# A change to a kernel

A Trainium2 kernel in Tile. Each change is traced through the code before it is run; then its result is given, and at the end why.

## The inputs

From the reference program:

~~~python
D_MODEL = 1024
BATCH = 1
SEQ = 256
DEPTH = 2
GRID_W = 64
CTX_LEN = 256
EPS = 1e-6
ROPE_THETA = 10000.0
Q_BLOCK = 128
LRU_WIDTH = 512
LRU_BLOCKS = 8
LRU_BLOCK = LRU_WIDTH // LRU_BLOCKS
CONV_W = 4
LRU_C = 8.0
MLA_HEADS = 8
MLA_Q_RANK = 256
MLA_KV_RANK = 128
MLA_NOPE = 64
MLA_ROPE = 32
MLA_V = 64
MLA_SCALE = (MLA_NOPE + MLA_ROPE) ** -0.5
GQA_HEADS = 8
GQA_KV_HEADS = 2
GQA_GROUP = GQA_HEADS // GQA_KV_HEADS
GQA_DIM = 64
GQA_SCALE = GQA_DIM ** -0.5
N_BRANCH = 3
BRANCH_W = 512
N_GROUPS = 4
EXPERTS_PER_GROUP = 8
N_EXPERTS = N_GROUPS * EXPERTS_PER_GROUP
TOP_K = 2
D_EXPERT = 256
KV_SIZES = (LRU_WIDTH, MLA_KV_RANK, MLA_ROPE, GQA_KV_HEADS * GQA_DIM, GQA_KV_HEADS * GQA_DIM)
Q_SIZES = (LRU_WIDTH, MLA_Q_RANK, GQA_HEADS * GQA_DIM, N_BRANCH * D_MODEL)
KV_SIDE = LRU_WIDTH + MLA_KV_RANK + MLA_ROPE + 2 * GQA_KV_HEADS * GQA_DIM
D_IN = KV_SIDE + LRU_WIDTH + MLA_Q_RANK + GQA_HEADS * GQA_DIM + N_BRANCH * D_MODEL
~~~

The reference program's inputs, by name, type and shape:

~~~text
x: float32 [1, 256, 1024]
c: float32 [1, 1024]
ctx: float32 [1, 256, 1024]
c_ctx: float32 [1024]
w_mod: float32 [2, 1024, 6144]
b_mod: float32 [2, 6144]
g_mix: float32 [2, 1024]
g_ffn: float32 [2, 1024]
w_in: float32 [2, 1024, 5280]
conv_w: float32 [2, 4, 512]
conv_b: float32 [2, 512]
lru_wa: float32 [2, 2, 8, 64, 64]
lru_ba: float32 [2, 2, 512]
lru_wi: float32 [2, 2, 8, 64, 64]
lru_bi: float32 [2, 2, 512]
lru_lambda: float32 [2, 2, 512]
mla_gq: float32 [2, 256]
mla_wuq: float32 [2, 256, 768]
mla_gkv: float32 [2, 128]
mla_wukv: float32 [2, 128, 1024]
gqa_gq: float32 [2, 64]
gqa_gk: float32 [2, 64]
w_branch: float32 [2, 3, 512, 1024]
w_out: float32 [2, 1024, 1024]
moe_wg: float32 [2, 1024, 4]
moe_bg: float32 [2, 4]
moe_we: float32 [2, 1024, 32]
moe_be: float32 [2, 32]
moe_w1: float32 [2, 32, 1024, 256]
moe_w3: float32 [2, 32, 1024, 256]
moe_w2: float32 [2, 32, 256, 1024]
g_final: float32 [1024]
~~~

## The kernel

This version passes the check below. Parts that the changes do not touch are left out, as marked.

~~~python
import math
import numpy as np
import concourse.bass as bass
import concourse.tile as tile
from concourse import mybir
F32 = mybir.dt.float32
F32R = mybir.dt.float32r
BF16 = mybir.dt.bfloat16
I32 = mybir.dt.int32
AF = mybir.ActivationFunctionType
ALU = mybir.AluOpType
AX = mybir.AxisListType.X
PSUM = bass.MemoryType.PSUM
D, SEQ, CTX, DEPTH = 1024, 256, 256, 2
EPS = 1e-6
CAP = 64
NE = 32
W_BLOCKS = [(0, 256), (256, 256), (512, 160), (672, 256), (928, 256), (1184, 256),
            (1440, 256), (1696, 256), (1952, 256)] + [(2208 + 256 * i, 256) for i in range(12)]
W_OFF = {}
_o = 0
for _c, _n in W_BLOCKS:
    W_OFF[_c] = (_o, _n)
    _o += 8 * _n
CI, CPM, CPG, CON, COH, CTR, CRT, CIO, CSL = 0, 128, 256, 384, 416, 448, 576, 1600, 1856
NC = 1872 + 32
SGM, SGF, SCW, SCB, SBA, SBI, SLM, SGQ, SGKV, SHQ, SHK, SBM, SBR, SWR = (
    0, 8, 16, 32, 36, 44, 52, 60, 62, 63, 64, 65, 113, 114)
NS = 114 + 8 * 36
class Net:
    def __init__(self, tc, ap, dbg=None):
        self.tc, self.nc, self.ap, self.dbg = tc, tc.nc, ap, dbg or {}
        self.fallback, self.nw, self.na = True, 3, (19, 20)
        self.wcnt = 0
        self.nb1 = 16
        self.nxs, self.nxm, self.npre = (2, 7), ((2, 2, 6), (2, 1, 4)), (2, 7)
    def ps(self, tag, shape=(128, 512), dt=F32, name=None):
        return self.pp.tile(list(shape), dt, tag=tag, name=name or "ps_" + tag)
    def tiny(self, shape, dt=F32, name="ty"):
        return self.ty.tile(list(shape), dt, name=name)
    def tiny1(self, shape, dt=F32, name="ty"):
        return self.ty1.tile(list(shape), dt, name=name)
    def dump(self, name, ap):
        if name in self.dbg:
            self.nc.sync.dma_start(self.dbg[name], ap)
    def mark(self, name, ins):
        if hasattr(self, "marks"):
            self.marks.append((name, ins.ins.name))
    def dumpi(self, name, i, ap):
        if name in self.dbg:
            self.nc.sync.dma_start(self.dbg[name][:, i, :], ap)
    def wblock(self, src, shape):
        pool, n, tag = self.ring[self.wcnt % len(self.ring)]
        self.wcnt += 1
        return self.wfill(pool.tile([128, 2048], F32, tag=tag, name="wblk", bufs=n), src, shape)
    def wfill(self, t, src, shape):
        n = int(np.prod(shape))
        v = t[:, :n]
        if len(shape) == 2:
            v = v.rearrange("p (a b) -> p a b", b=shape[1])
        elif len(shape) == 3:
            v = v.rearrange("p (a b c) -> p a b c", b=shape[1], c=shape[2])
        if src is not None:
            self.nc.sync.dma_start(v if len(src.shape) == len(v.shape) else t[:, :n], src)
        return v
    def win(self, l, c):
        off, n = W_OFF[c]
        return self.wblock(self.ap["w_in"][l, :, off:off + 8 * n].rearrange("p (k c) -> p k c", c=n), (8, n))
    def rsqrt(self, out, ms, shape):
        v = self.nc.vector
        y, t = out, self.tiny(shape, name="nt")
        v.tensor_scalar(y.bitcast(I32), ms.bitcast(I32), -0.5, 1597463007.0, op0=ALU.mult, op1=ALU.add)
        for _ in range(3):
            v.tensor_tensor(t, y, y, op=ALU.mult)
            v.scalar_tensor_tensor(t, t, -0.5, ms, op0=ALU.mult, op1=ALU.mult)
            v.scalar_tensor_tensor(y, t, 1.5, y, op0=ALU.add, op1=ALU.mult)
    def bcast_rows(self, ps, cols):
        for t, c in enumerate(cols):
            self.nc.tensor.transpose(ps[:, 128 * t:128 * t + 128], c, self.ident)
    def stat(self, p, j, off, T, n=1):
        sq = self.sqp.tile([128, 512], F32, tag="sq", name="sq")
        self.nc.scalar.activation(sq[:, :T], self.xT[:, j, off:off + T], AF.Square)
        if j % n == 0:
            self.sqs = []
        self.sqs.append(sq)
        if j % n == n - 1:
            for i, sq in enumerate(self.sqs):
                q = (j - n + 1 + i) % 4
                self.nc.tensor.matmul(p[32 * q:32 * q + 32, :T], self.ones32, sq[:, :T], start=j < 4, stop=j >= 4)
    def stat_add(self, p, j, off, T):
        nc = self.nc
        sq = self.rows() if j == 0 else self.sqp.tile([128, 512], F32, tag="sq", name="sq")
        nc.scalar.activation(sq[:, :T], self.xT[:, j, off:off + T], AF.Square)
        if j == 0:
            self.ssum = sq
        elif j < 7:
            self.gtt(self.ssum[:, :T], self.ssum[:, :T], sq[:, :T], ALU.add)
        else:
            for t in range(T // 128):
                for i, q in enumerate((self.ssum, sq)):
                    nc.tensor.matmul(p[:, t:t + 1], q[:, 128 * t:128 * t + 128], self.ones32[:, :1],
                                     start=i == 0, stop=i == 1)
    def rows(self):
        return self.sqp.tile([128, 512], F32, tag="rows", name="rows")
    def row_sums(self, rows, T):
        nc, TT = self.nc, T // 128
        pc = self.ps("t", (128, 4, 128))
        for t in range(TT):
            nc.tensor.transpose(pc[:, t, :], rows[:, 128 * t:128 * t + 128], self.ident)
        ss = self.tiny([128, TT], name="ss")
        nc.vector.reduce_sum(ss, pc[:, :TT, :].rearrange("p t (c r) -> p t c r", r=32)[:, :, :, 0], axis=AX)
        return ss
    def rstd(self, ss, T):
        TT = T // 128
        ms = self.tiny([128, TT], name="ms")
        self.nc.vector.tensor_scalar(ms, ss[:, :TT], 1.0 / D, EPS, op0=ALU.mult, op1=ALU.add)
        r = self.tiny([128, TT], name="rs")
        self.rsqrt(r, ms, [128, TT])
        return r
    def rstd_b(self, r, T):
        pb = self.ps("m")
        self.bcast_rows(pb, [r[:, t:t + 1].to_broadcast([128, 128]) for t in range(T // 128)])
        return pb
    def norm(self, pb, off, T, G, SH, j, out):
        nc = self.nc
        for s in range(T // 256):
            r = 1 - s if T == 512 else 0
            c = slice(256 * s, 256 * s + 256)
            nc.vector.scalar_tensor_tensor(out[:, c], self.xT[:, j, off:off + T][:, c], G[:, j, r:r + 1], pb[:, c],
                                           op0=ALU.mult, op1=ALU.mult)
            nc.scalar.activation(out[:, c], out[:, c], AF.Identity, bias=SH[:, j, r:r + 1])
    def norm_split(self, pb, G, SH, j, hi, lo):
        nc = self.nc
        t = self.sqp.tile([128, 512], F32, tag="sq", name="hf")
# ... lines 135 to 144 left out
        if j % 2 == 0:
            self.split(t, hi, lo, nc.gpsimd)
    def split(self, src, hi, lo, eng=None):
        self.nc.scalar.activation(hi, src, AF.Copy)
        if eng is None:
            self.nc.vector.tensor_tensor(lo, src, hi.bitcast(F32), op=ALU.subtract)
        else:
            self.gtt(lo, src, hi.bitcast(F32), ALU.subtract)
    def gtt(self, out, a, b, op):
        self.nc.gpsimd.tensor_tensor(out, a, b, op=op)
    def gcopy(self, out, a):
        self.nc.gpsimd.tensor_scalar(out, a, 1.0, None, op0=ALU.mult)
    def wsplit(self, w, c0, nk, m=128, eng=None):
        parts = []
        for k0 in range(0, nk, 4):
            t = self.mx.tile([128, 2, 4, 128], F32R, tag="sp", name="spl")
            hi, lo = t[:, 0, :, :m], t[:, 1, :, :m]
            self.split(w[:, k0:k0 + 4, c0:c0 + m], hi, lo, eng)
            parts += [(hi[:, k], lo[:, k]) for k in range(4)]
        return parts
    def dense(self, p, w, x, cs, first=True, last=True, mark=None):
        nk = len(x)
        for k in range(nk):
            (hi, lo), (xh, xl) = w[k], x[k]
            i = self.nc.tensor.matmul(p, hi, xh[:, cs], start=first and k == 0, stop=False)
            if k == 0 and mark:
                self.mark(mark, i)
            self.nc.tensor.matmul(p, hi, xl[:, cs], start=False, stop=False)
            self.nc.tensor.matmul(p, lo, xh[:, cs], start=False, stop=last and k == nk - 1)
    def gr(self, tag, name, dt=F32, shape=(128, 512)):
        return self.mx.tile(list(shape), dt, tag=tag, name=name)
    def gl(self, tag, name, dt=F32):
        return self.mx.tile([128, self.Tq], dt, tag="b" if tag == "a" and self.Tq == 256 else tag, name=name)
    def mod_steps(self, l, b):
        st = {}
        def step(k):
            if k == 0:
                st["p"] = self.ps("d")
            p = st["p"]
            w = self.pre.pop(0) if self.pre and (l, b) == (1, 1) else self.wblock(self.mod_src(l, b, k), (2048,))
            for c in range(4):
                self.nc.tensor.matmul(p[32 * c:32 * c + 32, :], self.csil[:, k, :], w[:, 512 * c:512 * c + 512],
                                      start=k == 0, stop=k == 7)
            if k == 7:
                self.mod_end(l, b, p)
        return [lambda k=k: step(k) for k in range(8)]
    def mod_src(self, l, b, k):
        return self.ap["w_mod"][l, 128 * k:128 * k + 128, 2048 * b:2048 * b + 2048]
    def mod_first(self, l):
        nc, st = self.nc, {}
        def step(h, k2):
# ... lines 196 to 226 left out
            m = self.sqp.tile([128, 512], F32, tag="rows", name="mrow")
# ... lines 228 to 240 left out
    def mod_end(self, l, b, p):
        nc = self.nc
        m = self.sqp.tile([128, 512], F32, tag="rows", name="mrow")
        nc.vector.tensor_copy(m, p)
        pt = self.ps("t", (128, 4, 128))
# ... lines 246 to 248 left out
        src = pt.rearrange("p j (c q) -> p c j q", q=32)
# ... lines 250 to 252 left out
        M, sm = self.modT[l], self.small[l]
# ... lines 254 to 260 left out
    def router_cols(self, l):
        nc, v = self.nc, self.nc.vector
        M, sm = self.modT[l], self.small[l]
# ... lines 264 to 274 left out
        v.tensor_copy(self.rrow[l], p[:, :, :36])
    def gain(self, sc, g):
        for r in range(2):
            self.nc.vector.scalar_tensor_tensor(sc[:, :, r], sc[:, :, r], 1.0, g, op0=ALU.add, op1=ALU.mult)
    def proj(self, tag, w, c0, m, cs, hT, mark=None, xs=None):
        p = self.ps(tag)
        self.dense(p[:m, cs], self.wsplit(w, c0, 8, m), hT, xs or cs, mark=mark)
        return p
    def mixer(self, l, pb):
        nc, tc = self.nc, self.tc
        v, s, g = nc.vector, nc.scalar, nc.gpsimd
        sm, M = self.small[l], self.modT[l]
# ... lines 287 to 289 left out
        L, A, Z = slice(lo, 512), slice(0, 512), slice(0, Tq)
# ... lines 291 to 301 left out
        def xsplit(kh, i):
            return self.wsplit(w[i // 2][:, 4 * kh:4 * kh + 4], 128 * (i % 2), 4)
# ... lines 304 to 310 left out
        def domods(n):
            for _ in range(min(n, len(mods))):
                mods.pop(0)()
        bd = []
        for i in range(4):
            t = self.mx.tile([128, 4, 128], F32, tag="z" if full else "a", name="bd")
# ... lines 317 to 319 left out
        ps = [self.ps("acc"), self.ps("acc"), self.ps("s"), self.ps("s")]
# ... lines 321 to 338 left out
        wuq = self.mx.tile([128, 2, 768], F32, tag="wuq", name="wuq")
        nc.sync.dma_start(wuq, ap["mla_wuq"][l].rearrange("(k p) c -> p k c", p=128))
        wukv = self.mx.tile([128, 1024], F32, tag="wukv", name="wukv")
# ... lines 342 to 344 left out
        def lru(i2):
            A_, G_ = {}, {}
            T = self.gr("lt", "lt", F32, (128, 4, 512))
# ... lines 348 to 381 left out
        def sq_of(p, cs):
            q = self.sqp.tile([128, 512], F32, tag="sq", name="sqn")
            s.activation(q[:, cs], p[:, cs], AF.Square)
            return q
        def tok_major(rows, parts):
            pc = self.ps("t", (128, 4, 128))
            for t in range(4):
                n = parts(t)
                if n:
                    nc.tensor.transpose(pc[:, t, :n], rows[:n, 128 * t:128 * t + 128], self.ident[:n, :n])
            return pc
        def rope_in(x, n, perm, cs, sn, eng):
            pr = self.ps("m")
            nc.tensor.matmul(pr[:n, :256], perm[:n, :n], x[:n], start=True, stop=True)
            a = self.sqp.tile([128, 512], F32, tag="sq", name="ra")
            v.tensor_tensor(a[:n, :256], pr[:n, :256], sn[:n], op=ALU.mult)
            if eng is v:
                v.tensor_tensor(x[:n], x[:n], cs[:n], op=ALU.mult)
            else:
                self.gtt(x[:n], x[:n], cs[:n], ALU.mult)
            v.tensor_tensor(x[:n], x[:n], a[:n, :256], op=ALU.add)
# ... lines 403 to 409 left out
        rows = self.sqp.tile([128, 512], F32, tag="rows", name="rows")
# ... lines 411 to 439 left out
        def gates(i2):
            w = self.win(l, 928 + 256 * i2)
            for i in (2 * i2, 2 * i2 + 1):
                p = self.proj("acc", w, 128 * (i % 2), 128, L, hT)
                a, x = self.gl("z", "ga"), self.gl("gt", "gx")
                s.activation(x, p[:, L], AF.Copy)
                s.activation(a, p[:, L], AF.Square, scale=0.044715 ** 0.5)
                v.scalar_tensor_tensor(a, a, 1.0, x, op0=ALU.add, op1=ALU.mult)
                s.activation(a, a, AF.Tanh, scale=0.7978845608028654)
                v.scalar_tensor_tensor(a, a, 1.0, x, op0=ALU.add, op1=ALU.mult)
                gel.append(a)
# ... lines 451 to 465 left out
        st = {}
# ... lines 467 to 475 left out
            pp = self.ps("acc")
# ... lines 477 to 487 left out
        def softmax(pS, n, rs):
            nb = self.tiny([128, 1], name="nb")
            v.reduce_max(nb, pS[:, :n], axis=AX, negate=True)
            v.tensor_tensor(nb, nb, rs, op=ALU.mult)
            P = self.gr("a", "P")
            sm_ = self.tiny([128, 1], name="sm")
            s.activation(P[:, :n], pS[:, :n], AF.Exp, bias=nb, scale=rs, accum_out=sm_)
            r = self.tiny([128, 1], name="r")
            v.reciprocal(r, sm_)
            v.tensor_scalar(P[:, :n], P[:, :n], r, None, op0=ALU.mult)
            return P
        def attend(qk, vcols, po, rs):
            for st in range(t0 // 2, 2):
# ... lines 501 to 510 left out
                for c2 in range(nk // 256):
                    PT = []
# ... lines 513 to 527 left out
        def y_split(ys):
            out = []
            for i in range(4):
                hi, lw = self.gl("y", "yh", F32R), self.gl("y", "yl", F32R)
                self.split(ys[:, i], hi, lw)
                out.append((hi, lw))
            return out
        steps = [(0, j) for j in range(8)]
        def fill(y, n):
            for _ in range(n):
                b, j = steps.pop(0)
                merge(b, j, y)
                domods(-(-len(mods) // (24 - 8 * b - j)))
# ... lines 541 to 547 left out
        for i in range(4):
# ... lines 549 to 555 left out
            V = self.gr("a", "V", F32, (128, 4, 128))
# ... lines 557 to 561 left out
            QT = [self.gl("a", "QT") for _ in range(2)]
            KT = KTs[i % 2]
# ... lines 564 to 570 left out
            p2 = self.ps("m")
            nc.tensor.matmul(p2, wukv[:, 128 * i:128 * i + 128], ckv, start=True, stop=True)
            for hh in range(2):
                v.tensor_copy(KT[hh][0:64, :], p2[64 * hh:64 * hh + 64, :])
# ... lines 575 to 585 left out
        pa = self.ps("m")
        nc.tensor.matmul(pa[0:32, :], self.onesh, q, start=True, stop=True)
        rows = self.sqp.tile([128, 512], F32, tag="rows", name="rows")
        v.tensor_copy(rows[:32, :], pa[:32, :])
        pc = tok_major(rows, lambda t: 32)
        ms = self.tiny([128, 4, 2], name="kms")
        v.tensor_scalar(ms, pc[:, :, 0:2], 1.0 / 64, EPS, op0=ALU.mult, op1=ALU.add)
# ... lines 593 to 596 left out
        gvT = self.gr("a", "gvT")
        s.activation(gvT, p, AF.Copy)
        pb = self.ps("m")
        for t in range(4):
            for hh in range(2):
                nc.tensor.matmul(pb[64 * hh:64 * hh + 64, 128 * t:128 * t + 128],
                                 krs[:, t, hh:hh + 1].to_broadcast([128, 64]), self.ident, start=True, stop=True)
        v.tensor_tensor(gk, gk, pb, op=ALU.mult)
        kh, kl = [[self.gr("a", "gk" + n, F32R) for _ in range(2)] for n in "hl"]
        for kv in range(2):
            r, o = slice(64 * kv, 64 * kv + 64), slice(64 - 64 * kv, 128 - 64 * kv)
            self.split(gk[r], kh[kv][r], kl[kv][r])
            s.activation(kh[kv][o], gk[r], AF.Copy)
            self.gcopy(kl[kv][o], kl[kv][r].bitcast(F32))
        gq = []
        pa = self.ps("m")
        for i in range(4):
# ... lines 614 to 617 left out
            x = self.gl("a", "gq")
            s.activation(x, p[:, L], AF.Identity, scale=self.gqs[l][:, 2:3])
            nc.tensor.matmul(pa[32 * i:32 * i + 32, L], self.onesh, q[:, L], start=True, stop=True)
            gq.append(x)
        rows = self.sqp.tile([128, 512], F32, tag="rows", name="rows")
        v.tensor_copy(rows[:, L], pa[:, L])
        pc = tok_major(rows, lambda t: 128 if t >= t0 else 0)
        ms = self.tiny([128, 4, 8], name="qms")
        v.tensor_scalar(ms[:, t0:].rearrange("p t (c r) -> p t c r", r=2),
# ... lines 627 to 631 left out
        for t in range(4):
            nc.tensor.transpose(pv_[:, t, :], gvT[:, 128 * t:128 * t + 128], self.ident)
        gv = self.gr("a", "gv", F32, (128, 4, 128))
        s.activation(gv, pv_, AF.Copy)
        for i in range(4):
            rope_in(gq[i][:, Tq - 256:], 128, self.permG, self.cosG, self.sinG, g)
        steps += [(1, j) for j in range(8)]
        y2 = self.gr("lt", "y2", F32, (128, 4, Tq))
        for i in range(4):
            po = self.ps("o")
            kv = i // 2
            qk = []
            for hh in range(2):
                q = self.gl("a", "qs", F32R)
                r, o = slice(64 * hh, 64 * hh + 64), slice(64 - 64 * hh, 128 - 64 * hh)
                self.split(gq[i][r], q[r], q[o])
                qk.append([(q, kh[kv]), (q[r], kl[kv][r])])
            attend(qk, lambda c, hh: gv[:, c, 64 * kv:64 * kv + 64], po, lambda t, hh: qrs[:, t, 2 * i + hh:2 * i + hh + 1])
            v.tensor_copy(y2[:, i], po[:, L])
            fill(y1, 2)
        y2 = y_split(y2)
        self.ma_end()
        steps += [(2, j) for j in range(8)]
        fill(y2, 8)
        domods(99)
        T2 = 512 if l == 0 else 256
        x2 = 512 - T2
        pst, prt = self.ps("m"), self.ps("o")
        def tail(j):
            self.stat_add(pst, j, x2, T2)
            if j % 2 == 0:
                return
            for r in range(T2 // 256):
                for i in range(2):
                    nc.tensor.matmul(prt[64 * i:64 * i + 36, 256 * r:256 * r + 256],
                                     self.wrg[l][:, 1 - r if T2 == 512 else 0, j - 1 + i, :],
                                     self.xT[:, j - 1 + i, x2 + 256 * r:x2 + 256 * r + 256], start=j + r == 1,
                                     stop=j == 7, skip_group_check=True)
        for j in range(8):
            if j % 2 == 0:
                w = self.wblock(ap["w_out"][l, :, 2048 * (j // 2):2048 * (j // 2) + 2048]
                                .rearrange("p (k c) -> p k c", c=256), (8, 256))
# ... lines 674 to 679 left out
        tail(7)
        return pst, prt
    def eblock(self, l, i):
        e, n = 2 * (i // 6) + i % 2, i % 6 // 2
        if n < 2:
            return self.ap["moe_w13"][l, e, n], (4, 2, 256)
        return self.ap["moe_w2"][l, e].rearrange("(p k) f -> p k f", k=2), (2, 1024)
    def preload(self, l):
        i = len(self.pre)
        if i < self.npre[l]:
            t = self.wx.tile([128, 2048], F32, tag="wx", name="wblk", bufs=self.nxs[l])
            src = self.eblock(l, i) if l else (self.mod_src(1, 1, i), (2048,))
            self.pre.append(self.wfill(t, *src))
    def residual(self, j, p, plo, T, xlo, G):
        for s in range(T // 256):
            x = self.xT[:, j, xlo + 256 * s:xlo + 256 * s + 256]
            r = 1 if xlo + 256 * s < 256 else 0
            self.nc.vector.scalar_tensor_tensor(x, p[:, plo + 256 * s:plo + 256 * s + 256], G[:, j, r:r + 1], x,
                                                op0=ALU.mult, op1=ALU.add)
    def route(self, l, p, rs, T):
        nc = self.nc
        v, s, g = nc.vector, nc.scalar, nc.gpsimd
        TT = T // 128
        lt = self.sqp.tile([128, 512], F32, tag="rows", name="lgT")
        self.nc.gpsimd.memset(lt[:100, :T], 0.0)
        for i in range(2):
            s.activation(lt[64 * i:64 * i + 36, :T], p[64 * i:64 * i + 36, :T], AF.Copy)
        pt = self.ps("t", (128, 4, 128))
        for t in range(TT):
            nc.tensor.matmul(pt[:, t, :36], lt[:100, 128 * t:128 * t + 128], self.fold[:100], start=True, stop=True)
        Lg = self.tiny1([128, TT, 36], name="Lg")
        for t in range(TT):
            r = (1 if t < 2 else 0) if T == 512 else 0
            v.scalar_tensor_tensor(Lg[:, t, :], pt[:, t, :36], rs[:, t:t + 1], self.rrow[l][:, r, :],
                                   op0=ALU.mult, op1=ALU.add)
        gl, el = Lg[:, :, 0:4], Lg[:, :, 4:36].rearrange("p t (g e) -> p t g e", e=8)
        def b(x, n):
            return x[:, :, None].to_broadcast([128, TT, n])
        def b8(x):
            return x[:, :, :, None].to_broadcast([128, TT, 4, 8])
        gm = self.tiny1([128, TT], name="gm")
        v.reduce_max(gm, gl, axis=AX)
        m1 = self.tiny1([128, TT, 4], name="m1")
        v.reduce_max(m1, el, axis=AX)
        gd = self.tiny1([128, TT, 4], name="gd")
        v.tensor_tensor(gd, gl, b(gm, 4), op=ALU.subtract)
        d1 = self.tiny1([128, TT, 4, 8], name="d1")
        v.tensor_tensor(d1, el, b8(m1), op=ALU.subtract)
        goh = self.tiny1([128, TT, 4], name="goh")
        v.scalar_tensor_tensor(goh, gd, 0.0, self.down[:, :4][:, None, :].to_broadcast([128, TT, 4]),
                               op0=ALU.is_ge, op1=ALU.mult)
        d8 = self.down[:, None, :32].to_broadcast([128, TT, 32])
        fl = lambda x: x.rearrange("p t g e -> p t (g e)")
        oh1 = self.tiny1([128, TT, 4, 8], name="oh1")
# ... lines 734 to 760 left out
        ek = self.mo.tile([128, 2, TT], F32, tag="ek", name="ek")
        e64 = self.down[:, 64:96][:, None, :].to_broadcast([128, TT, 32])
        for k, o in enumerate((oh1, d1)):
            o = fl(o)
            v.tensor_tensor(o, Mk[:, k], e64, op=ALU.mult)
            v.reduce_sum(ek[:, k, :], o, axis=AX)
        rk = self.mo.tile([128, 2, TT], F32, tag="rk", name="rk")
        v.tensor_tensor(Mk, Mk, pr[:, None, :TT, :].to_broadcast([128, 2, TT, 32]), op=ALU.mult)
        v.reduce_sum(rk, Mk, axis=AX)
        kp = self.mo.tile([128, 4, TT], F32, tag="kp", name="kp")
        self.slots(kp, ek, rk, T, True)
        mc = self.tiny1([128, 1], name="mc")
        v.reduce_max(mc, pr[:, TT, :], axis=AX)
        v.tensor_scalar(mc, mc, float(CAP - 1), 1.0 / CAP, op0=ALU.add, op1=ALU.mult)
        mci = self.mo.tile([128, 1], I32, tag="mci", name="mci")
        v.tensor_scalar(mci, mc, -0.498, None, op0=ALU.add)
        ge = self.tiny1([128, TT, 4], name="ge")
        s.activation(ge, gd, AF.Exp)
# ... lines 779 to 788 left out
        v.reciprocal(den, den)
        v.tensor_tensor(kp[:, 2, :], pg, den, op=ALU.mult)
        v.tensor_tensor(kp[:, 3, :], kp[:, 2, :], e2, op=ALU.mult)
        return kp, ek, rk, mci
    def slots(self, kp, ek, rk, T, first=False):
        TT = T // 128
        v = self.nc.vector
        c = self.tiny([128, 2, TT], name="kc")
        v.tensor_scalar(c, rk, float(CAP), -1e6, op0=ALU.is_ge, op1=ALU.mult)
        if not first:
            a = self.tiny([128, 2, TT], name="ka")
            v.tensor_scalar(a, rk, 0.0, -1e6, op0=ALU.is_lt, op1=ALU.mult)
            v.tensor_tensor(c, c, a, op=ALU.add)
        v.tensor_tensor(kp[:, 0:2, :], rk, ek, op=ALU.add)
        v.tensor_tensor(kp[:, 0:2, :], kp[:, 0:2, :], c, op=ALU.add)
    def key_rows(self, kp, T):
        kr = self.mo.tile([128, 4, T], F32, tag="krow", name="krow")
        for i in range(4):
            p = self.ps("t")
            self.bcast_rows(p, [kp[:, i, t:t + 1].to_broadcast([128, 128]) for t in range(T // 128)])
            self.nc.scalar.activation(kr[:, i, :T], p[:, :T], AF.Copy)
        return kr
    def experts(self, l, T, xlo, hh, kp):
        nc = self.nc
        v, s, g = nc.vector, nc.scalar, nc.gpsimd
        TT = T // 128
        GF = self.modT[l][:, 40:48, :]
        ap = self.ap
        XG, W, H, CB, OB = {}, {}, {}, {}, {}
        def load(P):
            bs = [self.pre.pop(0) if self.pre else self.wblock(*self.eblock(l, i)) for i in range(6 * P, 6 * P + 6)]
            W[P] = [bs[0:2], bs[2:4], bs[4:6]]
        def gather(q):
# ... lines 822 to 825 left out
            G = self.mo.tile([128, TT, 256], F32R, tag="G", name="G", bufs=1)
# ... lines 827 to 830 left out
            xg = self.mo.tile([128, 8, 256], F32, tag="xg", name="xg", bufs=self.nxg)
            for j2 in range(4):
                p = self.ps("acc", (128, 2, 256))
# ... lines 834 to 843 left out
        def combiner(P):
            sid = self.sid[:, P:P + 1]
            Cp = self.mo.tile([128, T], F32R, tag="C", name="C", bufs=4)
# ... lines 847 to 850 left out
            for k in range(2):
                junk = self.sqp.tile([128, 512], F32, tag="sq", name="junk")
# ... lines 853 to 857 left out
        def up(P):
            combiner(P)
            xg, ws = XG[P // 2], W[P]
            ph = self.ps("s", (128, 2, 256))
            for k in range(8):
                for i in range(2):
                    c0 = 128 * (P % 2) + 64 * i
                    ii = nc.tensor.matmul(ph[64 * i:64 * i + 64], xg[:, k, c0:c0 + 64], ws[k // 4][i][:, k % 4],
                                          start=k == 0, stop=k == 7)
                    if k + i == 0:
                        self.mark(f"P{P}", ii)
            th = self.mo.tile([128, 256], F32, tag="th", name="th", bufs=2)
            s.activation(th, ph[:, 0, :], AF.Tanh, scale=0.5)
            v.scalar_tensor_tensor(th, th, 1.0, ph[:, 0, :], op0=ALU.add, op1=ALU.mult)
            he = self.mo.tile([128, 256], F32, tag="he", name="he", bufs=2)
            v.scalar_tensor_tensor(he, th, CB[P][1], ph[:, 1, :], op0=ALU.mult, op1=ALU.mult)
            H[P] = he
        def down(P):
            he, ws = H.pop(P), W.pop(P)
            pt = self.ps("t", (128, 2, 128))
            hv = he.rearrange("p (f k) -> p k f", k=2)
            for k in range(2):
                nc.tensor.transpose(pt[:, k, :], hv[:, k, :], self.ident)
            hT = self.mo.tile([128, 2, 128], F32, tag="heT", name="heT", bufs=2)
            v.tensor_copy(hT, pt)
            ob = [self.mo.tile([128, 1024], F32R, tag="ob", name="ob", bufs=self.nob) for _ in range(2)]
            for half in range(2):
                po = self.ps("o" if half == 0 else "m")
                for k in range(2):
                    for i in range(2):
                        nc.tensor.matmul(po[64 * i:64 * i + 64, :], hT[:, k, 64 * i:64 * i + 64],
                                         ws[2][i][:, k, 512 * half:512 * half + 512], start=k == 0, stop=k == 1)
                cs = slice(512 * half, 512 * half + 512)
                self.split(po, ob[0][:, cs], ob[1][:, cs])
            OB[P] = ob
        def combine(Ps, tail=None):
            o, c = [OB.pop(P) for P in Ps], [CB.pop(P) for P in Ps]
            m = 2 * len(Ps)
            for j in range(8):
                p = self.ps("acc")
                for n in range(m):
                    nc.tensor.matmul(p[:, :T], o[n // 2][n % 2][:, 128 * j:128 * j + 128], c[n // 2][0][:, :T],
                                     start=n == 0, stop=n == m - 1)
                self.residual(j, p, 0, T, xlo, GF)
                if tail:
                    tail(j)
        for P in range(16):
            load(P)
            q = P // 2
            if P == 0:
                gather(0)
                krow = self.key_rows(kp, T)
            if P == 15:
                combine((12, 13))
# ... lines 912 to 919 left out
                down(P - 1)
                gather(q + 1)
        down(15)
        tail, end = self.moe_end(l)
        combine((14, 15), tail)
        end()
    def moe_end(self, l):
        nc = self.nc
        v, s = nc.vector, nc.scalar
        if l < DEPTH - 1:
            p = self.ps("m")
            return lambda j: self.stat(p, j, 0, 512, 2), lambda: v.tensor_copy(self.nrow, p)
        ps = [[self.ps("s"), self.ps("s")], [self.ps("o"), self.ps("m")]]
        def tail(j):
            for t in range(2):
                nc.tensor.transpose(ps[t][j // 4][:, 128 * (j % 4):128 * (j % 4) + 128],
                                    self.xT[:, j, 256 + 128 * t:384 + 128 * t], self.ident)
        def end():
            ss = self.tiny([128, 2, 2], name="fss")
            for t in range(2):
                for h in range(2):
                    sq = self.sqp.tile([128, 512], F32, tag="sq", name="fsq")
                    s.activation(sq, ps[t][h], AF.Square, accum_out=ss[:, t, h:h + 1])
            ms = self.tiny([128, 2], name="fms")
            v.tensor_tensor(ms, ss[:, :, 0], ss[:, :, 1], op=ALU.add)
            v.tensor_scalar(ms, ms, 1.0 / D, EPS, op0=ALU.mult, op1=ALU.add)
            r = self.tiny([128, 2], name="frs")
            self.rsqrt(r, ms, [128, 2])
            for t in range(2):
                ot = self.mo.tile([128, 1024], F32, tag="ob", name="ot", bufs=self.nob)
                for h in range(2):
                    c = slice(512 * h, 512 * h + 512)
                    v.scalar_tensor_tensor(ot[:, c], ps[t][h], r[:, t:t + 1], self.grow[:, c],
                                           op0=ALU.mult, op1=ALU.mult)
                nc.sync.dma_start(self.ap["out"][0, 128 * t:128 * t + 128, :], ot)
        return tail, end
    def moe(self, l, pst, prt):
        nc, tc = self.nc, self.tc
        v, s = nc.vector, nc.scalar
        T = 512 if l == 0 else 256
        xlo = 512 - T
        TT = T // 128
        M = self.modT[l]
        if l == DEPTH - 1:
            self.grow = self.mo.tile([128, D], F32, tag="grow", name="grow")
            nc.scalar.dma_start(self.grow, self.ap["gfin"].to_broadcast([128, D]))
        shr = [self.mo.tile([128, 1024], F32, tag="ob", name="shr", bufs=self.nob) for _ in range(TT // 2)]
        for r, row in enumerate(shr):
            for j4 in range(2):
                p = self.ps("t")
                self.bcast_rows(p, [M[:, 24 + 4 * j4 + j, r:r + 1].to_broadcast([128, 128]) for j in range(4)])
                s.activation(row[:, 512 * j4:512 * j4 + 512], p, AF.Copy)
        xg = []
        for j in range(8):
            if j * T % 1024 == 0:
                hb = self.mo.tile([128, 1024], F32, tag="ob", name="hT2", bufs=self.nob)
            x = hb[:, j * T % 1024:j * T % 1024 + T]
            for q in range(T // 256):
                c = slice(256 * q, 256 * q + 256)
                r = 1 - q if T == 512 else 0
                src, gain = self.xT[:, j, xlo:xlo + T][:, c], M[:, 32 + j, r:r + 1]
                if (j + q) % 2:
                    s.activation(x[:, c], src, AF.Identity, scale=gain)
                else:
                    v.tensor_scalar(x[:, c], src, gain, None, op0=ALU.mult)
            xg.append(x)
        pt = {}
        def turn(t, j4):
            pt[t, j4] = p = self.ps(("acc", "s")[t % 2])
            for jj in range(4):
                nc.tensor.transpose(p[:, 128 * jj:128 * jj + 128], xg[4 * j4 + jj][:, 128 * t:128 * t + 128], self.ident)
        todo = [(t, j4) for t2 in range(0, TT, 2) for j4 in range(2) for t in (t2, t2 + 1)]
        for g in todo[:4]:
            turn(*g)
        rs = self.rstd(pst, T)
        kp, ek, rk, mci = self.route(l, prt, rs, T)
        if l == 0:
            for m in self.mods1[0:]:
                m()
        hh = [self.mo.tile([128, TT, 8, 128], F32R, tag=f"hh{i}", name=f"hh{i}") for i in range(2)]
        for n, (t, j4) in enumerate(todo):
            f = self.sqp.tile([128, 512], F32, tag="sq", name="hf")
            r = (1 if t < 2 else 0) if T == 512 else 0
            v.scalar_tensor_tensor(f, pt[t, j4], rs[:, t:t + 1], shr[r][:, 512 * j4:512 * j4 + 512],
                                   op0=ALU.mult, op1=ALU.add)
            hi, lw = [h[:, t, :, 64 * j4:64 * j4 + 64] for h in hh]
            f = f.rearrange("p (a k) -> p k a", k=8)
            s.activation(hi, f, AF.Copy)
            self.gtt(lw, f, hi.bitcast(F32), ALU.subtract)
            if n + 4 < len(todo):
                turn(*todo[n + 4])
        if l < DEPTH - 1:
            self.nrow = self.rows()
        self.experts(l, T, xlo, hh, kp)
        if self.fallback:
            n = nc.values_load(mci[0:1, 0:1], min_val=0, max_val=8)
            with tc.If(n > 1):
                with tc.For_i(1, n, 1):
                    v.tensor_scalar(rk, rk, float(-CAP), None, op0=ALU.add)
                    self.slots(kp, ek, rk, T)
                    self.experts(l, T, xlo, hh, kp)
    def build(self):
        nc, tc, ap = self.nc, self.tc, self.ap
        v, s, g = nc.vector, nc.scalar, nc.gpsimd
        import contextlib
        es = contextlib.ExitStack()
        with es:
            cp = es.enter_context(tc.tile_pool(name="cp", bufs=1))
            self.ty = es.enter_context(tc.tile_pool(name="ty", bufs=2))
            self.ty1 = es.enter_context(tc.tile_pool(name="ty1", bufs=1))
            sqp = es.enter_context(tc.tile_pool(name="sqp", bufs=1)).tile
            self.sqp = type("SQ", (), {"tile": staticmethod(
                lambda sh, dt, tag, name: sqp(sh, dt, tag=tag, name=name, bufs={"sq": 3, "rows": 1}[tag]))})
            self.wp = es.enter_context(tc.tile_pool(name="wp", bufs=self.nw))
            self.pp = es.enter_context(tc.tile_pool(name="pp", bufs=1, space=PSUM))
            _t = self.pp.tile
            nb = {"acc": 2, "s": 2, "t": 1, "o": 1, "m": 1, "d": 1}
            self.pp = type("PP", (), {"tile": staticmethod(lambda sh, dt, tag, name: _t(sh, dt, tag=tag, name=name, bufs=nb[tag]))})
            cin = cp.tile([128, 16], F32, name="cin")
            nc.scalar.dma_start(cin, ap["cvec"])
            self.cp = cp
            self.cst = cst = cp.tile([128, NC], F32, name="cst")
            nc.scalar.dma_start(cst[:, :CTR], ap["consts"][:, :CTR])
            self.small = [cp.tile([128, NS], F32, name=f"small{l}") for l in range(DEPTH)]
            nc.scalar.dma_start(self.small[0], ap["small"][0])
            self.ident = cst[:, CI:CI + 128]
            self.permM = cst[:, CPM:CPM + 128]
            self.permG = cst[:, CPG:CPG + 128]
# ... lines 1048 to 1052 left out
            th = cp.tile([128, 16], F32, name="cth")
            s.activation(th, cin[:, 0:16], AF.Tanh, scale=0.5)
            v.scalar_tensor_tensor(th, th, 1.0, cin[:, 0:16], op0=ALU.add, op1=ALU.mult)
            self.csil = cp.tile([128, 8, 32], F32, name="csil")
            v.tensor_scalar(self.csil[:, :, 0], th[:, 0:8], 0.5, None, op0=ALU.mult)
            v.tensor_scalar(self.csil[:, :, 1:], th[:, 8:16][:, :, None].to_broadcast([128, 8, 31]), 0.5, None,
                            op0=ALU.mult)
            self.modT = [cp.tile([128, 48, 2], F32, name=f"modT{l}") for l in range(DEPTH)]
            self.wrg = [cp.tile([128, 2 - l, 8, 36], F32, name=f"wrg{l}") for l in range(DEPTH)]
            self.rrow = [cp.tile([128, 2, 36], F32, name=f"rrow{l}") for l in range(DEPTH)]
            self.xT = cp.tile([128, 8, 512], F32, name="xT")
            for l in range(DEPTH):
                self.wcnt, self.ring, self.pre = 0, [(self.wp, self.nw, "w")], []
                with tc.tile_pool(name="mx", bufs=1) as mx:
                    right = [contextlib.ExitStack() for _ in range(2)]
                    ma = right[0].enter_context(tc.tile_pool(name="ma", bufs=1, side="right"))
                    nbm = {"h": 16, "y": 8, "z": 8, "a": self.na[l], "b": self.nb1, "lt": 1, "gt": 2, "sp": 3,
                           "wuq": 1, "wukv": 1}
                    own = {t: ma.tile if t in ("lt", "wuq", "wukv") or t == "a" and l else mx.tile for t in nbm}
                    def ma_end():
                        right[0].close()
                        self.wx = right[1].enter_context(tc.tile_pool(name="wx", bufs=1, side="right"))
                    self.ma_end = ma_end
                    self.mx = type("MX", (), {"tile": staticmethod(
                        lambda sh, dt, tag, name, bufs=None: own[tag](sh, dt, tag=tag, name=name, bufs=nbm[tag]))})
                    if l == 0:
                        pb = self.load_x()
                    else:
                        pb = self.rstd_b(self.rstd(self.row_sums(self.nrow, 512), 512), 512)
                    pst, prt = self.mixer(l, pb)
                self.dump(f"xm{l}", self.xT)
                with tc.tile_pool(name="mo", bufs=1) as mo:
                    self.mo = mo
                    nm, self.nxg, self.nob = self.nxm[l]
                    self.wcnt, self.ring = 0, [r for r in ((self.wp, self.nw, "w"), (self.wx, self.nxs[l], "wx"),
                                                           (mo, nm, "wm")) for _ in range(r[1])]
                    self.moe(l, pst, prt)
                right[1].close()
                self.dump(f"xe{l}", self.xT)
    def load_x(self):
        nc, ap = self.nc, self.ap
        src = [ap["ctx"][0, 0:128], ap["ctx"][0, 128:256], ap["x"][0, 0:128], ap["x"][0, 128:256]]
        pst = self.ps("m")
        xs = []
        for h in range(2):
            for t in range(4):
                x = self.gr("y", "xs")
                nc.sync.dma_start(x, src[t][:, 512 * h:512 * h + 512])
                xs.append(x)
        for j in range(8):
            p = self.ps("acc", (128, 4, 128))
            for t in range(4):
                nc.tensor.transpose(p[:, t, :], xs[4 * (j // 4) + t][:, 128 * (j % 4):128 * (j % 4) + 128], self.ident)
            (nc.vector.tensor_copy if j % 2 else nc.scalar.copy)(self.xT[:, j, :].rearrange("p (t q) -> p t q", q=128), p)
        for j in range(8):
            self.stat(pst, j, 0, 512)
        rows = self.rows()
        nc.vector.tensor_copy(rows, pst)
        return self.rstd_b(self.rstd(self.row_sums(rows, 512), 512), 512)
    def late_consts(self):
        nc, ap, cp, cst = self.nc, self.ap, self.cp, self.cst
# ... lines 1114 to 1116 left out
        self.down = cp.tile([128, 96], F32, name="down")
# ... lines 1118 to 1120 left out
        self.tri = cp.tile([128, 128], BF16, name="tri")
        v.tensor_copy(self.tri, cst[:, CTR:CTR + 128])
        self.fold = cp.tile([128, 36], F32, name="fold")
        v.tensor_tensor(self.fold, self.ident[:, :36], self.ident[:, 64:100], op=ALU.add)
        self.onesb = cp.tile([128, 128], BF16, name="onesb")
        v.memset(self.onesb, 1.0)
        self.lru_sp, self.lru_sn, self.hba, self.hbi, self.gqs = [], [], [], [], []
        for l in range(DEPTH):
            self.prep_cols(cp, l)
    def prep_cols(self, cp, l):
# ... lines 1131 to 1134 left out
        a = cp.tile([128, 8], F32, name=f"la{l}")
        v.tensor_scalar(a, lam, -1.0, None, op0=ALU.mult)
        v.tensor_tensor(a, a, lam, op=ALU.min)
        e = cp.tile([128, 8], F32, name=f"le{l}")
        s.activation(e, a, AF.Exp)
        d = cp.tile([128, 8], F32, name=f"ld{l}")
# ... lines 1141 to 1144 left out
        acc = cp.tile([128, 8], F32, name=f"lc{l}")
# ... lines 1146 to 1150 left out
        v.tensor_tensor(acc, acc, e, op=ALU.mult)
        m = cp.tile([128, 8], F32, name=f"lm{l}")
        v.tensor_scalar(m, lam, -1.0, 0.0, op0=ALU.mult, op1=ALU.max)
        v.scalar_tensor_tensor(acc, acc, 2.0, m, op0=ALU.mult, op1=ALU.add)
        sp = cp.tile([128, 8], F32, name=f"lsp{l}")
        v.tensor_scalar(sp, acc, 2.0, None, op0=ALU.mult)
        self.lru_sp.append(sp)
        sn = cp.tile([128, 8], F32, name=f"lsn{l}")
        v.tensor_scalar(sn, acc, -4.0, None, op0=ALU.mult)
        self.lru_sn.append(sn)
        hb = cp.tile([128, 16], F32, name=f"hb{l}")
        v.tensor_scalar(hb, sm[:, SBA:SBA + 16], 0.5, None, op0=ALU.mult)
        self.hba.append(hb[:, 0:8])
        self.hbi.append(hb[:, 8:16])
        gq = cp.tile([128, 3], F32, name=f"gqs{l}")
        v.tensor_scalar(gq[:, 0:2], sm[:, SGQ:SGQ + 2], 96 ** -0.5, None, op0=ALU.mult)
        v.tensor_scalar(gq[:, 2:3], sm[:, SHQ:SHQ + 1], 0.125, None, op0=ALU.mult)
        self.gqs.append(gq)
def _rope(n, rot):
    f32 = np.float32
    rows = n // 64
    row = np.repeat(np.arange(rows), 64).astype(f32)
    col = np.tile(np.arange(64), rows).astype(f32)
    q = rot // 4
    fr = (f32(10000.0) ** (-np.arange(q, dtype=f32) / f32(q))).astype(f32)
    ang = np.concatenate([row[:, None] * fr, col[:, None] * fr], -1)
    return np.cos(ang).astype(f32), np.sin(ang).astype(f32)
# ... lines 1178 to 1199 left out
def _cols(a):
    a = np.asarray(a)
    return a.reshape(-1, 128).T
def prepare(I):
    I = {k: np.asarray(a) for k, a in I.items()}
# ... lines 1205 to 1233 left out
        for gi, nm in enumerate(("lru_wa", "lru_wi")):
# ... lines 1235 to 1256 left out
def kernel(**inputs):
    import concourse.bacc as _bacc
    from concourse.bass_utils import run_bass_kernel_spmd as _run
    ins = prepare(inputs)
    nc = _bacc.Bacc("TRN2", target_bir_lowering=False, num_devices=1)
    ap = {k: nc.dram_tensor(k, a.shape, mybir.dt.from_np(a.dtype), kind="ExternalInput").ap() for k, a in ins.items()}
    ap["out"] = nc.dram_tensor("out_0_dram", (1, SEQ, D), F32, kind="ExternalOutput").ap()
    with tile.TileContext(nc) as tc:
        net = Net(tc, ap)
        net.build()
    r = _run(nc, [ins], core_ids=[0])
    return r.results[0]["out_0_dram"]
~~~

## The check

Each version is built for the chip and then run in the instruction-level simulator with its race detector on. The run must end, and the outputs must be finite and agree with the reference within bounds. A version can fail by a data race, a semaphore race, a deadlock, NaN or inf, wrong values, a read of memory that it has not written, or a refusal by the build. The simulator fills memory that was never written with NaN and refuses most reads of bytes that still belong to an earlier tile. Tile gives a tile its slot at its first write; tiles of one tag take their slots in the order in which the code first writes them, while other ready work may be reordered; a deadlock over slots is found when the kernel is built.

## Change 1, to the kernel above

~~~diff
--- before.py
+++ after.py
@@ -33,7 +33,7 @@
         self.fallback, self.nw, self.na = True, 3, (19, 20)
         self.wcnt = 0
         self.nb1 = 16
-        self.nxs, self.nxm, self.npre = (2, 7), ((2, 2, 6), (2, 1, 4)), (2, 7)
+        self.nxs, self.nxm, self.npre = (2, 7), ((2, 2, 6), (3, 1, 3)), (2, 7)
     def ps(self, tag, shape=(128, 512), dt=F32, name=None):
         return self.pp.tile(list(shape), dt, tag=tag, name=name or "ps_" + tag)
     def tiny(self, shape, dt=F32, name="ty"):
~~~

### Trace

1. The diff has one hunk, in `Net.__init__`. `self.nxm[1]` goes from `(2, 1, 4)` to `(3, 1, 3)`; layer 0 keeps `(2, 2, 6)`. Through `nm, self.nxg, self.nob = self.nxm[l]`, layer 1 gets `nm` 3 (tag "wm"), `nxg` 1 as before (tag "xg"), and `nob` 3 (tag "ob"). No shape, PSUM bank or index is written differently.

2. Weight ring. `self.ring` becomes three entries of "w", seven of "wx" and three of "wm", 13 in all where there were 12. `wblock` takes `self.ring[self.wcnt % len(self.ring)]`, so blocks visit each pool in proportion to its slots. A pair takes six blocks in `load(P)`, and `W.pop(P)` in `down(P)` gives up the handles. The first seven come from `self.pre`, filled before the MoE and bounded by `self.npre[1]` = 7, which equals `nxs[1]`. Does ring slot 3, the first "wx" entry, collide with a preload? Its new tile is a later tile of the same tag and waits for the preloaded tile's readers, pair 0's matmuls, which need no later block. The extra weight slot only loosens this ring.

3. Space. "wm" tiles are 2048 × 4 = 8192 bytes per partition, so one more adds 8192. "ob" tiles are 1024 × 4 = 4096, so one less frees 4096. Net growth is 4096 bytes.
   The large printed items in layer 1 are: constants and `xT` about 34,864; `sqp` 8192; "w" 24,576; "wx" 57,344; "wm" 24,576; "xg" 8192; "G" 2048; "C" 4096; "ob" 12,288; "th", "he" and "heT" 6144; "hh0" and "hh1" 16,384; "krow" 4096; "grow" 4096; small "mo" tiles 128. That makes 207,024.
   Against about 208 KiB, about 5,800 bytes remain for `ty`, `ty1` and unseen tiles. Printed `ty1` tiles take about 1.9 KB and `ty` about 1.1 KB. Lines 734 to 760, `gather`, `combiner` and parts of `build` and `prep_cols` are partly left out, so the total cannot be formed. A refusal for space stays possible and is not shown.

4. "ob" before the experts in layer 1. T = 256, TT = 2. `shr` takes TT // 2 = 1 tile. `hT2` is allocated where `j * T % 1024 == 0`, at j = 0 and j = 4: two tiles. Do three fit? Slots 0, 1 and 2 hold `shr`, `hT2` and `hT2`, all three needed by the `turn` transposes and the `hf` operations. With `nob` = 3 every one gets a slot, none waits, and the `todo` loop, `len(todo)` = 4, finishes their reads. This part closes at exactly three.

5. "ob" in the experts. `down(P)` does `ob = [self.mo.tile([128, 1024], F32R, tag="ob", name="ob", bufs=self.nob) for _ in range(2)]`, and `self.split(po, ob[0][:, cs], ob[1][:, cs])` writes both. Two slots per pair. `OB[P] = ob` holds them until `combine` does `OB.pop(P)`. Lines 912 to 919 are left out, so the middle-trip call order is unseen, but the end is printed: `down(15)`, then `combine((14, 15), tail)`.

6. Can tiles of pair 14 be free before pair 15 is written? `combine((14, 15))` pops OB[14] and OB[15], so m = 4. For each j in 0..7 it runs n = 0..3 on `o[n // 2][n % 2][:, 128 * j:128 * j + 128]`. Pair 14's first tile is last read at j = 7, n = 0. In program order the j = 0, n = 2 and n = 3 matmuls, which read pair 15's hi and lo tiles, come earlier on TensorE. The Trainium skill's TensorE page states that matmuls start and complete in program order.

7. Slots by hand, taking the best case of all three free. Pair 14 hi takes one, pair 14 lo the second, pair 15 hi the third. The write of pair 15 lo, `self.nc.vector.tensor_tensor(lo, src, hi.bitcast(F32), op=ALU.subtract)`, needs a fourth. It must wait for a release of pair 14 hi, whose release depends on all of its readers through j = 7.

8. Is there any way round? j = 0 accumulates one PSUM group that ends at `stop=n == m - 1`, n = 3, reading pair 15 lo. The "acc" tag has two banks: j = 2 needs j = 0's bank back, after `self.residual` has read the finished sum. So j = 7 cannot run before j = 0, n = 3 even if matmuls were reordered. The cycle is closed: pair 15 lo waits on pair 14 hi's release, which waits on j = 7, which waits on pair 15 lo. `combine((12, 13))` has the same need. The former four slots were the exact minimum; layer 0's six are untouched.

9. Forecast: the cycle over "ob" slots in layer 1 holds on every schedule and should be found when the kernel is built. The 4096 bytes of growth are the lesser, unproven risk of a space refusal. No value is expected to be computed.

Verdict before the run: it deadlocks (chance of passing: 3 in 100).

### Result

The version deadlocked.

~~~text
DeadlockException: Deadlock detected!
Tile C_13596 (needed by I-13597, InstTensorScalarPtr from kernel.py::847) is waiting for a slot of tag 'C' (without tag= or offset=, a tile's tag is its name) of pool 'mo' (bufs=4); all of that tag's slots are held by C_13215, C_13257, C_13370, C_13435.
Tile G_13764 (needed by I-13765, InstTensorScalarPtr from kernel.py::828) is waiting for a slot of tag 'G' (without tag= or offset=, a tile's tag is its name) of pool 'mo' (bufs=1); all of that tag's slots are held by G_13538.
Tile kq_14214 (needed by I-14215, InstTensorScalarPtr from kernel.py::825) is waiting for a slot of tag 'kq' (without tag= or offset=, a tile's tag is its name) of pool 'ty' (bufs=2); all of that tag's slots are held by kq_13762, kq_13988.
Tile ob_13408 (needed by I-13415, InstTensorTensor from kernel.py::150) is waiting for a slot of tag 'ob' (without tag= or offset=, a tile's tag is its name) of pool 'mo' (bufs=3); all of that tag's slots are held by ob_13294, ob_13295, ob_13407.
Tile ps_acc_13479 (needed by I-13480, InstMatmult from kernel.py::899) is waiting for a slot of tag 'acc' of pool 'pp' (bufs=2); all of that tag's slots are held by ps_acc_13467, ps_acc_13473.
Tile ps_o_13522 (needed by I-13523, InstMatmult from kernel.py::888) is waiting for a slot of tag 'o' of pool 'pp' (bufs=1); all of that tag's slots are held by ps_o_13409.
Tile ps_m_13529 (needed by I-13530, InstMatmult from kernel.py::888) is waiting for a slot of tag 'm' of pool 'pp' (bufs=1); all of that tag's slots are held by ps_m_13416.
Tile pw1_13830 (needed by I-13831, InstTensorScalarPtr from kernel.py::856) is waiting for a slot of tag 'pw1' (without tag= or offset=, a tile's tag is its name) of pool 'ty' (bufs=2); all of that tag's slots are held by pw1_13604, pw1_13669.
[cut]
~~~

## Trying a fix

Steps 7 and 8 found this: ob_13408, pair lo, waits while ob_13294, ob_13295 and ob_13407 hold all three "ob" slots; the acc line is the combine of step 8. The fourth slot must return, with `grow` sharing the tag to pay its 4096 bytes.

~~~diff
--- before.py
+++ after.py
@@ -34,5 +34,5 @@
         self.wcnt = 0
         self.nb1 = 16
-        self.nxs, self.nxm, self.npre = (2, 7), ((2, 2, 6), (3, 1, 3)), (2, 7)
+        self.nxs, self.nxm, self.npre = (2, 7), ((2, 2, 6), (3, 1, 4)), (2, 7)
     def ps(self, tag, shape=(128, 512), dt=F32, name=None):
         return self.pp.tile(list(shape), dt, tag=tag, name=name or "ps_" + tag)
@@ -936,4 +936,6 @@
                                     self.xT[:, j, 256 + 128 * t:384 + 128 * t], self.ident)
         def end():
+            self.grow = self.mo.tile([128, D], F32, tag="ob", name="grow", bufs=self.nob)
+            nc.sync.dma_start(self.grow, self.ap["gfin"].to_broadcast([128, D]))
             ss = self.tiny([128, 2, 2], name="fss")
             for t in range(2):
@@ -961,7 +963,4 @@
         TT = T // 128
         M = self.modT[l]
-        if l == DEPTH - 1:
-            self.grow = self.mo.tile([128, D], F32, tag="grow", name="grow")
-            nc.scalar.dma_start(self.grow, self.ap["gfin"].to_broadcast([128, D]))
         shr = [self.mo.tile([128, 1024], F32, tag="ob", name="shr", bufs=self.nob) for _ in range(TT // 2)]
         for r, row in enumerate(shr):
~~~

Four "ob" slots hold both pairs until `combine` ends. Only then do `grow` and the two `ot` tiles need three of them, and each fallback pass reloads `grow` itself. The third "wm" slot stays. The space total equals the failing version's 207,024 printed bytes plus small tiles. The main risk is a space refusal if that version never reached the final space check; left-out uses of `grow` are a lesser one. Chance of passing: 85 in 100.

The patched version passed the check.

The run confirms that four "ob" slots and the third "wm" slot fit and pass together; it was not run on a chip. The patch cures the fault. It takes back the saved "ob" slot and gives up the early load of `grow`, which is now written in `end()`, on the sync queue, and waits there for an "ob" slot. Moving `grow` was not tested alone. Another place is `combine`, taking one pair before the next `down`; the middle calls are left out.

## Why change 1 failed

The rule that decides the case is that a tile gets its slot at its first write, and the slot is free again only after every reader of the tile. The first half comes from the check's statement; the count comes from the code, where `down(P)` writes two tiles per pair and `combine` reads two pairs in every j. Before the change, the 4 in `(2, 1, 4)` met that count exactly.

On a chip. The build stops while the instructions are being ordered, so no program exists and nothing reaches a chip.

On a chip. The build stops while the instructions are being ordered, so no program exists and nothing reaches a chip.

The trace in hindsight. Steps 5 to 8 decided it: two tiles per pair, two pairs read together in every j, three slots, and two "acc" banks that keep j = 7 behind j = 0.

Step 7 worked on pairs 14 and 15, because the calls in the middle trips are left out. The printed ids point to an earlier meeting place, likely the first combination of layer 1: the four held "C" tiles would be pairs 0 to 3 and `C_13596` the fifth. The arithmetic is the same there.

Step 3 left the space open. The patched version adds 4096 bytes for "ob" and drops the 4096 of `grow`, so it comes to the same 207,024 printed bytes as change 1, with the same unseen tiles. It passed, so change 1 was not short of space in SBUF. The deadlock was its fault.

To carry over. When the slot count of a tag is lowered, count the tiles that one consumer reads together before any of them can be released. Here two pairs of hi and lo tiles needed four slots, whatever bytes were saved. Bytes for another buffer can come from a tile that is needed only after those slots are free.
